# A change to a kernel

A Trainium2 kernel in Tile. Each change is traced through the code before it is run; then its result is given, and at the end why.

## The inputs

From the reference program:

~~~python
D_MODEL = 1024
BATCH = 1
SEQ = 1024
DEPTH = 1
DEC_BATCH = 1
DEC_SEQ = 64
PAST_LEN = 128
CHUNK = 64
SB_HEADS = 8
SB_HEAD_DIM = 128
SB_WIDTH = SB_HEADS * SB_HEAD_DIM
SB_BLOCK = 128
LRU_WIDTH = 1024
LRU_BLOCKS = 8
LRU_BLOCK_DIM = LRU_WIDTH // LRU_BLOCKS
CONV_WIDTH = 4
LRU_C = 8.0
MEM_TOKENS = 256
MEM_HEADS = 4
MEM_HEAD_DIM = 256
MEM_WIDTH = MEM_HEADS * MEM_HEAD_DIM
N_BRANCH = 3
FFN_HIDDEN = -(-8 * D_MODEL // (3 * 256)) * 256
IN_WIDTH = 3 * SB_WIDTH + 2 * LRU_WIDTH + MEM_WIDTH + N_BRANCH * D_MODEL
EPS = 1e-6
kernel_name = "stickbreak_rglru_memxattn_encoder_step"
~~~

The reference program's inputs, by name, type and shape:

~~~text
x_prompt: float32 [1, 1024, 1024]
x_sample: float32 [1, 64, 1024]
mem_prompt: float32 [1, 256, 1024]
cache_sb_k: float32 [1, 1, 8, 128, 128]
cache_sb_v: float32 [1, 1, 8, 128, 128]
state_conv: float32 [1, 1, 3, 1024]
state_lru_h: float32 [1, 1, 1024]
cache_mem_k: float32 [1, 1, 4, 256, 256]
cache_mem_v: float32 [1, 1, 4, 256, 256]
norm_mix_g: float32 [1, 1024]
w_in: float32 [1, 1024, 9216]
b_merge: float32 [1, 3072]
conv_w: float32 [1, 4, 1024]
conv_b: float32 [1, 1024]
lru_wa: float32 [1, 8, 128, 128]
lru_ba: float32 [1, 1024]
lru_wx: float32 [1, 8, 128, 128]
lru_bx: float32 [1, 1024]
lru_a_logit: float32 [1, 1024]
q_norm_g: float32 [1, 256]
k_norm_g: float32 [1, 256]
mem_norm_g: float32 [1, 1024]
w_mem_k: float32 [1, 1024, 1024]
w_mem_v: float32 [1, 1024, 1024]
w_br_sb: float32 [1, 1024, 1024]
w_br_lru: float32 [1, 1024, 1024]
w_br_mem: float32 [1, 1024, 1024]
w_out: float32 [1, 1024, 1024]
norm_ffn_g: float32 [1, 1024]
w_ffn_gate: float32 [1, 1024, 2816]
w_ffn_up: float32 [1, 1024, 2816]
w_ffn_down: float32 [1, 2816, 1024]
~~~

## The kernel

This version passes the check below. Parts that the changes do not touch are left out, as marked.

~~~python
import math
from contextlib import ExitStack
import concourse.bass as bass
import concourse.tile as tile
from concourse import mybir
from concourse._compat import with_exitstack
from concourse.masks import make_identity
F32 = mybir.dt.float32
F32R = mybir.dt.float32r
BF16 = mybir.dt.bfloat16
AF = mybir.ActivationFunctionType
ALU = mybir.AluOpType
PSUM = bass.MemoryType.PSUM
DRAM = bass.MemoryType.DRAM
P = 128
D = 1024
KT = D // P
SEQ = 1024
DSEQ = 64
T = SEQ + DSEQ
NTOK = 9
CH = ((0, 364), (364, 364), (728, 360))
PAST = 128
H = 8
MEM = 256
MH = 4
MHD = 256
# ... lines 28 to 31 left out
CQ, CK, CV, CXL, CGL, CQM, CGATE = 0, 1024, 2048, 3072, 4096, 5120, 6144
LT = 1092
LCH = ((0, 364), (364, 364), (728, 364))
LSEG = ((0, SEQ), (SEQ + 3, DSEQ))
@with_exitstack
def kernel_body(ctx: ExitStack, tc: tile.TileContext, x_prompt, x_sample, mem_prompt, cache_sb_k, cache_sb_v,
                      state_conv, state_lru_h, cache_mem_k, cache_mem_v, norm_mix_g, w_in, b_merge, conv_w, conv_b,
                      lru_wa, lru_ba, lru_wx, lru_bx, lru_a_logit, q_norm_g, k_norm_g, mem_norm_g, w_mem_k, w_mem_v,
                      w_br_sb, w_br_lru, w_br_mem, w_out, norm_ffn_g, w_ffn_gate, w_ffn_up, w_ffn_down,
                      y_prompt, y_sample, o_sbk_p, o_sbv_p, o_conv_p, o_h_p, o_mk, o_mv,
                      o_sbk_s, o_sbv_s, o_conv_s, o_h_s):
    nc = tc.nc
    V, S, G, TE = nc.vector, nc.scalar, nc.gpsimd, nc.tensor
    cst = ctx.enter_context(tc.tile_pool(name="cst", bufs=1))
# ... lines 46 to 51 stand in the diff
        (h_eng or S.copy)(h, src)
        (l_eng or V).tensor_sub(l, src, f32(h))
    def load_raw(src, name):
        k, n = src.shape[0] // P, src.shape[1]
        raw = wpl.tile([P, T], F32, tag="raw", name=name, bufs=RAWB)
        v = raw[:, : k * n].rearrange("p (k n) -> p k n", k=k)
# ... lines 58 to 63 stand in the diff
        wl = wpl.tile([P, KT, P], F32R, tag="wl", name=name + "l")
        split(wh[:, :nk], wl[:, :nk], v, l_eng=l_eng)
        return wh, wl
    def mm3(out, lh, ll, rh, rl, start, stop):
# ... lines 68 to 78 stand in the diff
    def rstd(pool, ss, width, name):
        r = pool.tile(list(ss.shape), F32, tag=name, name=name)
        V.tensor_scalar(r, ss, 1.0 / width, EPS, op0=ALU.mult, op1=ALU.add)
        G.tensor_tensor(r, r, mhalf[: ss.shape[0], : ss.shape[1]], op=ALU.pow)
        return r
    ident = cst.tile([P, P], F32, name="ident")
    make_identity(nc, ident)
    identb = cst.tile([P, P], BF16, name="identb")
    V.tensor_copy(identb, ident)
    mask = cst.tile([P, P], BF16, name="mask")
    G.memset(mask, 0.0)
    G.affine_select(mask, mask, pattern=[[-1, P]], compare_op=ALU.is_gt, fill=MASKED, base=0, channel_multiplier=1)
    ones1 = cst.tile([P, 1], F32, name="ones1")
    V.memset(ones1, 1.0)
    mhalf = cst.tile([P, 16], F32, name="mhalf")
# ... lines 94 to 99 stand in the diff
    PNM, PNF, PNE = 128, 136, 144
    clog = cst.tile([P, 8], F32, name="clog")
    nclog = cst.tile([P, 8], F32, name="nclog")
    with ExitStack() as c1:
        sb = c1.enter_context(tc.tile_pool(name="sb", bufs=2))
# ... lines 105 to 112 stand in the diff
        ptags = ("e", "e", "e", "kvf", "kvf")
        xts = []
        for t in range(NTOK):
            n = P if t < 8 else DSEQ
            xt = sb.tile([P, T], F32, tag=ptags[t % 5], name=f"x{t}", bufs=3 if ptags[t % 5] == "e" else 2)
            nc.sync.dma_start(xt[:n, :D], x_prompt[0, t * P:(t + 1) * P, :] if t < 8 else x_sample[0])
            xts.append((xt, n))
        pt = ps.tile([P, 2, 512], F32, tag="z", name="prt", bufs=2)
        TE.transpose(pt[:, 0, :24], pr2[:24, :], ident[:24, :24])
        V.tensor_copy(prm[:, PNM:], pt[:, 0, :24])
        for g in range(3):
            for t in range(3 * g, 3 * g + 3):
                xt, n = xts[t]
                junk = ps.tile([P, 2, 512], F32, tag="z", name="junk", bufs=2)
                S.activation(junk[:n].rearrange("p a b -> p (a b)"), xt[:n, :D], AF.Square,
                             accum_out=ssx[:n, t:t + 1])
                r = rstd(sb, ssx[:n, t:t + 1], D, "rx")
                V.tensor_scalar(xt[:n, :D], xt[:n, :D], r, None, op0=ALU.mult)
# ... lines 131 to 137 stand in the diff
                gk = prm[:, PNM + k:PNM + k + 1]
                S.activation(Ah[k][:, c0:c0 + w], p[:, :w], AF.Copy, scale=gk)
                V.scalar_tensor_tensor(Al[k][:, c0:c0 + w], p[:, :w], gk, f32(Ah[k][:, c0:c0 + w]),
                                       op0=ALU.mult, op1=ALU.subtract)
        for off, src in ((PB, b_merge[0]), (PCB, conv_b[0]), (PBA, lru_ba[0]), (PBX, lru_bx[0]),
                         (PAL, lru_a_logit[0]), (PSH, state_lru_h[0, 0]), (PQG, q_norm_g[0])):
            v = rows(src)
            nc.scalar.dma_start(pr1[off:off + v.shape[0], :], v)
        nc.scalar.dma_start(pr1[PCW:PCW + 32, :], conv_w[0].rearrange("w (r c) -> (w r) c", c=P))
        nc.scalar.dma_start(pr1[PSC:PSC + 24, :], state_conv[0, 0].rearrange("w (r c) -> (w r) c", c=P))
        pt = ps.tile([P, 512], F32, tag="tr", name="prt1")
        TE.transpose(pt[:, :122], pr1[:122, :], ident[:122, :122])
        V.tensor_copy(prm[:, :122], pt[:, :122])
        aTs_h = sb.tile([P, 2, 256], F32R, name="aTs_h", bufs=1)
        aTs_l = sb.tile([P, 2, 256], F32R, name="aTs_l", bufs=1)
        V.memset(f32(aTs_h), 0.0)
        V.memset(f32(aTs_l), 0.0)
        S.preload_act_table_set("natural_log_exp_and_others")
        X = (Ah, Al)
        inv = 1.0 / math.sqrt(P)
        def sb_proj(h):
            qh = sb.tile([P, T], F32R, tag="qh", name=f"qh{h}")
            ql = sb.tile([P, T], F32R, tag="ql", name=f"ql{h}")
            kh = sb.tile([P, 1280], F32R, tag="kh", name=f"kh{h}")
# ... lines 162 to 175 stand in the diff
                    n = P if g < 2 else DSEQ
                    p = ps.tile([P, 512], F32, tag="tr", name="kvt")
# ... lines 178 to 184 stand in the diff
                                          st.rearrange("p (t d) -> p t d", d=P))
                    else:
                        nc.sync.dma_start(out_s, st[:n, :P])
                    if dst is not None:
                        t0 = 4 * g if g < 2 else 9
                        dh = dst[0][:n, t0:t0 + m, :].rearrange("p t d -> p (t d)")
                        dl = dst[1][:n, t0:t0 + m, :].rearrange("p t d -> p (t d)")
                        split(dh, dl, st[:n, :m * P], l_eng=G)
            kf = sb.tile([P, T], F32, tag="kvf", name=f"kf{h}")
            def k_ev(ci, s, n, p):
                V.tensor_copy(kf[:, s:s + n], p)
                m = min(n, SEQ - s)
                split(kh[:, s:s + m], kl[:, s:s + m], kf[:, s:s + m], l_eng=G)
# ... lines 198 to 204 stand in the diff
            G.memset(f32(kh[:, 1216:]), 0.0)
            G.memset(f32(kl[:, 1216:]), 0.0)
            split(vh[:, 8, :], vl[:, 8, :], past[:, P:2 * P], l_eng=G)
# ... lines 208 to 214 stand in the diff
            ev = e if len(z.shape) == 2 else e.rearrange("p (a b) -> p a b", a=z.shape[1])
            S.activation(ev, z, AF.Abs)
            S.activation(e, e, AF.Exp, scale=-1.0)
            S.activation(e, e, AF.Ln, bias=1.0)
            V.scalar_tensor_tensor(ev, z, 0.0, ev, op0=ALU.max, op1=ALU.add)
            V.tensor_tensor_scan(e[:, ::-1], ones1[:n].to_broadcast([n, L]), e[:, ::-1], 0.0,
                                 op0=ALU.mult, op1=ALU.add)
            V.tensor_sub(ev, z, ev)
            S.activation(e, e, AF.Exp)
        def sb_attn(h, qkv):
            qh, ql, kh, kl, vh, vl = qkv
            def o_out(p, s, n):
                ot = sb.tile([P, 256], F32, tag="ot", name="ot")
                S.copy(ot[:, :n], p[:, :n])
                nc.sync.dma_start(o_scr[0][h][:, s:s + n], ot[:, :n])
            for pr in range(4):
                es = []
                for i in (2 * pr, 2 * pr + 1):
# ... lines 233 to 237 left out
                    for a in range(nh):
                        last = a == nh - 1
                        mm3(z[:, a, :wd], qh[:, d0:d0 + P], ql[:, d0:d0 + P], kh[:, a * wd:(a + 1) * wd],
                            kl[:, a * wd:(a + 1) * wd], True, not last)
                        if last:
# ... lines 243 to 246 left out
                av = ps.tile([P, 512], F32, tag="av", name="av")
                nkb = 2 * pr + 2
                for g0 in range(0, nkb, 4):
# ... lines 250 to 252 left out
                    for half in range(2):
                        n = min(gn, nkb - 1 + half - g0)
                        p = ps.tile([P, 4, P], F32, tag="tr", name="at")
                        for j in range(n):
                            kb = g0 + j
                            TE.transpose(p[:, j, :], es[half][:, kb * P:(kb + 1) * P], ident)
                        cs = slice(half * P, half * P + P)
                        split(ah[:, :n, cs], al[:, :n, cs], p[:, :n, :])
                        if n < gn:
                            G.memset(f32(ah[:, n, cs]), 0.0)
                            G.memset(f32(al[:, n, cs]), 0.0)
                    for j in range(gn):
                        kb = g0 + j
                        mm3(av[:, :256], vh[:, kb, :], vl[:, kb, :], ah[:, j, :], al[:, j, :], kb == 0, kb == nkb - 1)
                o_out(av, pr * 256, 256)
            z = ps.tile([P, 2, 512], F32, tag="z", name="zs", bufs=2)
            zs = z[:DSEQ, 0, :256]
            mm3(zs, qh[:, SEQ:T], ql[:, SEQ:T], kh[:, SEQ:], kl[:, SEQ:], True, False)
            TE.matmul(z[:DSEQ, 0, P:256], identb[:DSEQ, :DSEQ], mask[:DSEQ, :], start=False, stop=True)
            e = sb.tile([P, T], F32, tag="e", name="es", bufs=3)
            break_weights(e[:DSEQ, :256], zs, DSEQ, 256)
            p = ps.tile([P, 512], F32, tag="tr", name="ats")
            TE.transpose(p[:, :DSEQ], e[:DSEQ, :P], ident[:DSEQ, :DSEQ])
            TE.transpose(p[:DSEQ, P:P + DSEQ], e[:DSEQ, P:P + DSEQ], ident[:DSEQ, :DSEQ])
            split(aTs_h[:, 0, :DSEQ], aTs_l[:, 0, :DSEQ], p[:, :DSEQ])
            split(aTs_h[:DSEQ, 1, :DSEQ], aTs_l[:DSEQ, 1, :DSEQ], p[:DSEQ, P:P + DSEQ])
            av = ps.tile([P, 512], F32, tag="av", name="avs")
            mm3(av[:, :256], vh[:, 8, :], vl[:, 8, :], aTs_h[:, 0, :], aTs_l[:, 0, :], True, False)
            mm3(av[:, :256], vh[:DSEQ, 9, :], vl[:DSEQ, 9, :], aTs_h[:DSEQ, 1, :], aTs_l[:DSEQ, 1, :], False, True)
            o_out(av, SEQ, DSEQ)
        cur = sb_proj(0)
        for h in range(H):
            nxt = None
# ... lines 286 to 291 stand in the diff
        ps = c2.enter_context(tc.tile_pool(name="ps2", bufs=1, space=PSUM))
        al = prm[:, PAL:PAL + 8]
        t1 = lp.tile([P, 8], F32, name="sp1", bufs=1)
        t2 = lp.tile([P, 8], F32, name="sp2", bufs=1)
        t3 = lp.tile([P, 8], F32, name="sp3", bufs=1)
        S.activation(t1, al, AF.Abs)
        S.activation(t1, t1, AF.Exp, scale=-1.0)
        V.tensor_scalar(t2, t1, 2.0, None, op0=ALU.add)
# ... lines 300 to 303 left out
        for m in (15, 13, 11, 9, 7, 5, 3, 1):
            V.tensor_mul(t3, t3, t2)
            V.tensor_scalar(t3, t3, 1.0 / m, None, op0=ALU.add)
        V.scalar_tensor_tensor(t1, t1, 2.0, t3, op0=ALU.mult, op1=ALU.mult)
        V.tensor_scalar(t2, al, -1.0, 0.0, op0=ALU.mult, op1=ALU.max)
        V.tensor_add(t1, t1, t2)
        V.tensor_scalar(clog, t1, LRU_C, None, op0=ALU.mult)
        V.tensor_scalar(nclog, t1, -LRU_C, None, op0=ALU.mult)
        gwh, gwl = [], []
        for nm, src in (("wa", lru_wa), ("wx", lru_wx)):
            raw = wpl.tile([P, T], F32, tag="raw", name=nm + "r", bufs=RAWB)
            rv = raw[:, :D].rearrange("p (k n) -> p k n", k=KT)
            nc.sync.dma_start(rv, src[0].rearrange("b p e -> p b e"))
            a = lp.tile([P, KT, P], F32R, name=nm + "h", bufs=1)
            b = lp.tile([P, KT, P], F32R, name=nm + "l", bufs=1)
            split(a, b, rv)
            gwh.append(a)
            gwl.append(b)
        tail = lp.tile([P, 8, KT], F32, name="tail", bufs=1)
        for n in range(KT):
            col = lambda o: prm[:, o + n:o + n + 1]
            xl = lp.tile([P, LT + 3], F32, tag="xl", name=f"xl{n}")
            G.memset(xl[:, 0:3], 0.0)
            G.memset(xl[:, LT + 2:], 0.0)
            G.tensor_copy(xl[:, SEQ + 3:SEQ + 6], prm[:, PSC + n:PSC + 24:8])
            def x_ev(ci, s, m, p):
                a = min(m, SEQ - s)
                V.tensor_copy(xl[:, 3 + s:3 + s + a], p[:, :a])
# ... lines 332 to 338 stand in the diff
            G.memset(gl[:, SEQ:SEQ + 3], 0.0)
            G.memset(gl[:, LT - 1:], 0.0)
            def g_ev(ci, s, m, p):
                a = min(m, SEQ - s)
                S.activation(gl[:, s:s + a], p[:, :a], AF.Gelu_apprx_tanh)
# ... lines 344 to 350 stand in the diff
                V.scalar_tensor_tensor(xc, xl[:, i:i + LT], prm[:, PCW + 8 * i + n:PCW + 8 * i + n + 1], xc,
                                       op0=ALU.mult, op1=ALU.add)
            xh = lp.tile([P, LT], F32R, tag="xh", name=f"xh{n}", bufs=1)
            xr = lp.tile([P, LT], F32R, tag="xr", name=f"xr{n}", bufs=1)
            split(xh, xr, xc)
            rg = lp.tile([P, LT], F32, tag="rg", name=f"rg{n}", bufs=1)
            ig = lp.tile([P, LT], F32, tag="ig", name=f"ig{n}")
            for gi, (dst, bo) in enumerate(((rg, PBA), (ig, PBX))):
                for s, m in LCH:
                    p = ps.tile([P, 512], F32, tag="gt", name="gt", bufs=3)
                    mm3(p[:, :m], gwh[gi][:, n, :], gwl[gi][:, n, :], xh[:, s:s + m], xr[:, s:s + m], True, True)
                    S.activation(dst[:, s:s + m], p[:, :m], AF.Sigmoid, bias=col(bo))
# ... lines 363 to 365 left out
            S.activation(th, rg, AF.Tanh, scale=clog[:, n:n + 1])
            S.activation(aa, rg, AF.Exp, scale=nclog[:, n:n + 1])
            G.tensor_mul(a2, aa, aa)
            G.tensor_mul(ig, ig, xc)
            V.scalar_tensor_tensor(th, a2, 1.0, th, op0=ALU.add, op1=ALU.mult)
            S.activation(th, th, AF.Sqrt)
            V.tensor_mul(th, th, ig)
            hh = lp.tile([P, LT], F32, tag="a2", name=f"hh{n}", bufs=1)
            for gi, (s, m) in enumerate(LSEG):
                init = 0.0 if gi == 0 else col(PSH)
                V.tensor_tensor_scan(hh[:, s:s + m], aa[:, s:s + m], th[:, s:s + m], init, op0=ALU.mult, op1=ALU.add)
                G.tensor_copy(tail[:, 6 + gi, n:n + 1], hh[:, s + m - 1:s + m])
# ... lines 378 to 383 stand in the diff
        V.tensor_copy(to, p[:64, :P])
        for dst, a, b in ((o_conv_p[0, 0].rearrange("w (r c) -> (w r) c", c=P), 0, 24),
                          (o_conv_s[0, 0].rearrange("w (r c) -> (w r) c", c=P), 24, 48),
                          (o_h_p[0, 0].rearrange("(r c) -> r c", c=P), 48, 56),
# ... lines 388 to 395 stand in the diff
            for a in range(2):
# ... lines 397 to 403 stand in the diff
        nc.sync.dma_start(gkr, k_norm_g)
        G.partition_broadcast(gkb, gkr)
        mTh = mk.tile([P, KT, MEM], F32R, name="mTh", bufs=1)
        mTl = mk.tile([P, KT, MEM], F32R, name="mTl", bufs=1)
        mts = []
        for t in range(2):
            mt = mk.tile([P, D], F32, tag="mt", name=f"mt{t}")
            nc.sync.dma_start(mt, mem_prompt[0, t * P:(t + 1) * P, :])
            jk = mk.tile([P, D], F32, tag="jk", name=f"jk{t}", bufs=1)
            ss = mk.tile([P, 1], F32, tag="ss", name="ssm", bufs=4)
            S.activation(jk, mt, AF.Square, accum_out=ss)
            r = rstd(mk, ss, D, "rm")
            V.tensor_scalar(mt, mt, r, None, op0=ALU.mult)
            mts.append(mt)
        for k in range(KT):
            p = ps.tile([P, 512], F32, tag="tr", name="mtp", bufs=2)
            for t in range(2):
                TE.transpose(p[:, t * P:(t + 1) * P], mts[t][:, k * P:(k + 1) * P], ident)
            gk = prm[:, PNE + k:PNE + k + 1]
# ... lines 423 to 429 stand in the diff
            return p[:n, :MHD]
        def sq_sum(pool, p, n):
            jk = pool.tile([P, MHD], F32, tag="jk2", name="jk2", bufs=1)
            ss = pool.tile([P, 1], F32, tag="ss", name="ssk", bufs=4)
            S.activation(jk[:n], p, AF.Square, accum_out=ss[:n])
            return rstd(pool, ss[:n], MHD, "rk")
        mTh_k = [mTh[:, k, :] for k in range(KT)]
        mTl_k = [mTl[:, k, :] for k in range(KT)]
        for m in range(MH):
            w = load_w2(w_mem_k[0, :, m * MHD:(m + 1) * MHD], f"wmk{m}")
            for t in range(2):
                p = tok_proj(w, mTh_k, mTl_k, t * P, P)
                r = sq_sum(mk, p, P)
                ko = mk.tile([P, MHD], F32, tag="ko", name="ko", bufs=3)
                V.scalar_tensor_tensor(ko, p, r, gkb, op0=ALU.mult, op1=ALU.mult)
                nc.sync.dma_start(o_mk[0, 0, m, t * P:(t + 1) * P, :], ko)
            w = load_w2(w_mem_v[0, :, m * MHD:(m + 1) * MHD], f"wmv{m}")
            for t in range(2):
                p = tok_proj(w, mTh_k, mTl_k, t * P, P)
# ... lines 449 to 454 stand in the diff
        pTs_l = mp.tile([P, 2, 256], F32R, name="pTs_l", bufs=1)
        V.memset(f32(pTs_h), 0.0)
        V.memset(f32(pTs_l), 0.0)
        isq = 1.0 / math.sqrt(MHD)
        def mem_kv(src_k, src_v, nm):
            raw = wpl.tile([P, T], F32, tag="raw", name=nm + "raw", bufs=RAWB)
            raw = raw[:, :D].rearrange("p (t d) -> p t d", d=MHD)
            nc.sync.dma_start(raw[:, 0:2, :], src_k.rearrange("(t p) d -> p t d", p=P))
            nc.sync.dma_start(raw[:, 2:4, :], src_v.rearrange("(t p) d -> p t d", p=P))
            kh = mp.tile([P, 2, MEM], F32R, tag="kth" + nm[0], name=nm + "kh")
            kl = mp.tile([P, 2, MEM], F32R, tag="ktl" + nm[0], name=nm + "kl")
            vh = mp.tile([P, 2, MHD], F32R, tag="vth" + nm[0], name=nm + "vh")
            vl = mp.tile([P, 2, MHD], F32R, tag="vtl" + nm[0], name=nm + "vl")
            p = ps.tile([P, 2, MEM], F32, tag="tr", name="ktp", bufs=2)
            for c in range(2):
                for t in range(2):
                    TE.transpose(p[:, c, t * P:(t + 1) * P], raw[:, t, c * P:(c + 1) * P], ident)
            for c in range(2):
                gq = prm[:, PQG + c:PQG + c + 1]
                S.activation(kh[:, c, :], p[:, c, :], AF.Copy, scale=gq)
# ... lines 475 to 484 stand in the diff
                kh, kl, vh, vl = kvp if g < 2 else kvs
                if g < 2:
                    pTh = mp.tile([P, 2, 512], F32R, tag="pth", name="pth")
                    pTl = mp.tile([P, 2, 512], F32R, tag="ptl", name="ptl")
                else:
# ... lines 490 to 515 stand in the diff
                    for c in range(2):
                        TE.transpose(pt[:, c * P:c * P + n], pe[:n, c * P:(c + 1) * P], ident[:n, :n])
                    pv = pt[:, :2 * P].rearrange("p (c t) -> p c t", c=2)[:, :, :n]
# ... lines 519 to 525 stand in the diff
                    ot = mp.tile([P, 512], F32, tag="omt", name="omt")
# ... lines 527 to 588 stand in the diff
                if g < 2:
                    for j in range(4):
                        TE.transpose(p[:, j * P:(j + 1) * P], rv[:, 4 * g + j, :], ident)
                else:
                    TE.transpose(p[:, :DSEQ], rs, ident[:DSEQ, :DSEQ])
                n = 512 if g < 2 else DSEQ
                S.copy(mg[f][:, g * 512:g * 512 + n], p[:, :n])
            gk = prm[:, PNF + f:PNF + f + 1]
            def ev(ci, s, n, p):
                d = mg[f][:, s:s + n]
                V.tensor_add(d, d, p)
                S.activation(Bh[f][:, s:s + n], d, AF.Copy, scale=gk)
                V.scalar_tensor_tensor(Bl[f][:, s:s + n], d, gk, f32(Bh[f][:, s:s + n]),
                                       op0=ALU.mult, op1=ALU.subtract)
# ... lines 603 to 612 stand in the diff
            TE.matmul(stp[:n, t:t + 1], ssq[:, t * P:t * P + n], ones1, start=True, stop=True)
        st = cst.tile([P, NTOK], F32, name="st")
        V.memset(st, 1.0)
# ... lines 616 to 623 stand in the diff
            for j in range(4 if g < 2 else 1):
                t = 4 * g + j
                n = P if g < 2 else DSEQ
                TE.transpose(p[:, j * P:j * P + n], rt[:n, t:t + 1].to_broadcast([n, P]), ident[:n, :n])
# ... lines 628 to 642 stand in the diff
            hh = act.tile([P, T], F32R, tag=f"Ah{j % 6}", name=f"hh{j}")
# ... lines 644 to 655 stand in the diff
            for j in js:
                ffn_up(j, sil)
                if j + 1 < NH:
                    sil = ffn_gate(j + 1)
            fin = gi == len(groups) - 1
            Xg = ([hid_h[j] for j in js], [hid_l[j] for j in js])
            for f in range(KT):
# ... lines 663 to 669 stand in the diff
                        n = P if g < 2 else DSEQ
                        p = ps.tile([P, 512], F32, tag="tr", name="ytp", bufs=2)
# ... lines 672 to 678 stand in the diff
                            nc.sync.dma_start(y_prompt[0, g * 512:(g + 1) * 512, fs].rearrange("(t p) n -> p t n", p=P),
                                              yt[:, :512].rearrange("p (t n) -> p t n", n=P))
                        else:
                            nc.sync.dma_start(y_sample[0, :, fs], yt[:n, :P])
_INS = ["x_prompt", "x_sample", "mem_prompt", "cache_sb_k", "cache_sb_v", "state_conv", "state_lru_h", "cache_mem_k",
        "cache_mem_v", "norm_mix_g", "w_in", "b_merge", "conv_w", "conv_b", "lru_wa", "lru_ba", "lru_wx", "lru_bx",
        "lru_a_logit", "q_norm_g", "k_norm_g", "mem_norm_g", "w_mem_k", "w_mem_v", "w_br_sb", "w_br_lru", "w_br_mem",
        "w_out", "norm_ffn_g", "w_ffn_gate", "w_ffn_up", "w_ffn_down"]
_OUTS = [((1, SEQ, D), "float32"), ((1, DSEQ, D), "float32"),
         ((1, 1, H, SEQ, P), "float32"), ((1, 1, H, SEQ, P), "float32"),
         ((1, 1, 3, D), "float32"), ((1, 1, D), "float32"),
         ((1, 1, MH, MEM, MHD), "float32"), ((1, 1, MH, MEM, MHD), "float32"),
         ((1, 1, H, DSEQ, P), "float32"), ((1, 1, H, DSEQ, P), "float32"),
         ((1, 1, 3, D), "float32"), ((1, 1, D), "float32")]
def kernel(**inputs):
# ... lines 694 to 698 left out
    for name in _INS:
        a = np.ascontiguousarray(inputs[name])
        arrays[f"in_{name}_dram"] = a
        args.append(nc.dram_tensor(f"in_{name}_dram", a.shape, mybir.dt.from_np(a.dtype), kind="ExternalInput").ap())
    for i, (shape, dtype) in enumerate(_OUTS):
        args.append(nc.dram_tensor(f"out_{i}_dram", shape, mybir.dt.from_np(np.dtype(dtype)),
# ... lines 705 to 709 left out
~~~

## The check

Each version is built for the chip and then run in the instruction-level simulator with its race detector on. The run must end, and the outputs must be finite and agree with the reference within bounds. A version can fail by a data race, a semaphore race, a deadlock, NaN or inf, wrong values, a read of memory that it has not written, or a refusal by the build. The simulator fills memory that was never written with NaN and refuses most reads of bytes that still belong to an earlier tile. Tile gives a tile its slot at its first write; tiles of one tag take their slots in the order in which the code first writes them, while other ready work may be reordered; a deadlock over slots is found when the kernel is built. The race detector takes semaphore waits and drains, with what follows from them, as order. Queue order serves between TensorE's matmuls and transposes, except in the row-tile case below; on another engine it does not order a compute instruction's write after an earlier compute instruction's read, whatever the distance. It also counts as data races, when nothing orders them, two engines on one PSUM bank and 32-partition quadrant, reads included; two matmuls from different row tiles of one tiling mode into one bank and quadrant; and two Pool instructions in which different Q7 cores both read or both write the same 16 partitions, the cores being counted from each operand's start partition. A wait on an engine's compute instruction covers its earlier compute instructions. Most reads of SBUF or PSUM bytes last written under another tensor's name are refused, padding included.

## Change 1, to the kernel above

~~~diff
--- before.py
+++ after.py
@@ -46,6 +46,7 @@
     act = ctx.enter_context(tc.tile_pool(name="act", bufs=1))
     wpl = ctx.enter_context(tc.tile_pool(name="wpl", bufs=2))
     drm = ctx.enter_context(tc.tile_pool(name="drm", bufs=1, space=DRAM))
+    psm = ctx.enter_context(tc.tile_pool(name="psm", bufs=2, space=PSUM))
     def f32(t):
         return t.bitcast(F32)
     def split(h, l, src, h_eng=None, l_eng=None):
@@ -58,6 +59,10 @@
         nc.sync.dma_start(v, src.rearrange("(k p) n -> p k n", p=P))
         return v
     RAWB = 3
+    GATES_SB = (1, 1, 1, 1, 1, 1, 1, 2)
+    GATES_LRU = (0, 1, 0, 1, 0, 1, 0, 2)
+    GATES_MK = 3
+    GATES_MEM = (1, 1, 1, 3)
     def load_w(src, name, nk=KT, l_eng=None):
         v = load_raw(src, name + "r")
         wh = wpl.tile([P, KT, P], F32R, tag="wh", name=name + "h")
@@ -68,11 +73,11 @@
         TE.matmul(out, lh, rh, start=start, stop=False)
         TE.matmul(out, lh, rl, start=False, stop=False)
         TE.matmul(out, ll, rh, start=False, stop=stop)
-    def proj(ps, w, X, evac, nk=KT, chunks=CH, bufs=None):
+    def proj(w, X, evac, nk=KT, ps=None, bufs=2):
         wh, wl = w
         Xh, Xl = X
-        for ci, (s, n) in enumerate(chunks):
-            p = ps.tile([P, 512], F32, tag="mm", name="mm", bufs=bufs)
+        for ci, (s, n) in enumerate(CH):
+            p = (ps or psm).tile([P, 512], F32, tag="mm", name="mm", bufs=bufs)
             for k in range(nk):
                 mm3(p[:, :n], wh[:, k, :], wl[:, k, :], Xh[k][:, s:s + n], Xl[k][:, s:s + n], k == 0, k == nk - 1)
             evac(ci, s, n, p[:, :n])
@@ -94,6 +99,17 @@
     V.memset(mhalf, -0.5)
     Ah = [act.tile([P, T], F32R, name=f"Ah{k}", tag=f"Ah{k}") for k in range(KT)]
     Al = [act.tile([P, T], F32R, name=f"Al{k}", tag=f"Al{k}") for k in range(KT)]
+    gates_left = [(b, f) for b in range(3) for f in range(KT)]
+    def gate_tiles(count, eng=None):
+        for _ in range(min(count, len(gates_left))):
+            b, f = gates_left.pop(0)
+            def ev(ci, s, n, p):
+                st = wpl.tile([P, 512], F32, tag="stg", name="gst", bufs=3)
+                V.tensor_scalar(st[:, :n], p, prm[:, PB + 8 * b + f:PB + 8 * b + f + 1], None, op0=ALU.add)
+                nc.sync.dma_start(g_scr[b][f][:, s:s + n], st[:, :n])
+            c0 = CGATE + b * D + f * P
+            proj(load_w(w_in[0, :, c0:c0 + P], f"wg{b}{f}", l_eng=eng), (Ah, Al), ev)
+    g_scr = [[drm.tile([P, T], F32, name=f"g{b}_{k}") for k in range(KT)] for b in range(3)]
     o_scr = [[drm.tile([P, T], F32, name=f"o{b}_{k}") for k in range(KT)] for b in range(3)]
     prm = cst.tile([P, 152], F32, name="prm")
     PB, PCW, PCB, PBA, PBX, PAL, PSC, PSH, PQG = 0, 24, 56, 64, 72, 80, 88, 112, 120
@@ -105,8 +121,8 @@
         ps = c1.enter_context(tc.tile_pool(name="ps1", bufs=1, space=PSUM))
         def rows(src):
             return src.rearrange("(r c) -> r c", c=P)
-        pr1 = sb.tile([P, P], F32, tag="stg", name="pr1", bufs=3)
-        pr2 = sb.tile([P, P], F32, tag="stg", name="pr2", bufs=3)
+        pr1 = sb.tile([P, P], F32, name="pr1", bufs=1)
+        pr2 = sb.tile([P, P], F32, name="pr2", bufs=1)
         for off, src in ((PNM, norm_mix_g[0]), (PNF, norm_ffn_g[0]), (PNE, mem_norm_g[0])):
             nc.scalar.dma_start(pr2[off - P:off - P + 8, :], rows(src))
         ssx = sb.tile([P, NTOK], F32, name="ssx", bufs=1)
@@ -131,7 +147,7 @@
             c0 = g * 384
             w = min(384, T - c0)
             for k in range(KT):
-                p = ps.tile([P, 512], F32, tag="mm", name="xp", bufs=2)
+                p = psm.tile([P, 512], F32, tag="mm", name="xp")
                 for j in range(3):
                     xt, n = xts[3 * g + j]
                     TE.transpose(p[:, j * P:j * P + n], xt[:n, k * P:(k + 1) * P], ident[:n, :n])
@@ -162,14 +178,14 @@
             kl = sb.tile([P, 1280], F32R, tag="kl", name=f"kl{h}")
             vh = sb.tile([P, 10, P], F32R, tag="vh", name=f"vh{h}")
             vl = sb.tile([P, 10, P], F32R, tag="vl", name=f"vl{h}")
-            past = sb.tile([P, 512], F32, tag="stg", name=f"past{h}", bufs=3)
+            past = wpl.tile([P, 512], F32, tag="stg", name=f"past{h}", bufs=3)
             nc.sync.dma_start(past[:, :P], cache_sb_k[0, 0, h])
             nc.sync.dma_start(past[:, P:2 * P], cache_sb_v[0, 0, h])
             def q_ev(ci, s, n, p):
                 S.activation(qh[:, s:s + n], p, AF.Copy, scale=inv)
                 V.scalar_tensor_tensor(ql[:, s:s + n], p, inv, f32(qh[:, s:s + n]), op0=ALU.mult, op1=ALU.subtract)
             w = load_w(w_in[0, :, CQ + h * P:CQ + (h + 1) * P], f"wq{h}", l_eng=G)
-            proj(ps, w, X, q_ev, bufs=2)
+            proj(w, X, q_ev)
             def kv_tokens(src, out_p, out_s, dst=None):
                 for g in range(3):
                     m = 4 if g < 2 else 1
@@ -178,7 +194,7 @@
                     for j in range(m):
                         t = 4 * g + j
                         TE.transpose(p[:n, j * P:(j + 1) * P], src[:, t * P:t * P + n], ident)
-                    st = sb.tile([P, 512], F32, tag="stg", name="kvs", bufs=3)
+                    st = wpl.tile([P, 512], F32, tag="stg", name="kvs", bufs=3)
                     V.tensor_copy(st[:n, :m * P], p[:n, :m * P])
                     if g < 2:
                         nc.sync.dma_start(out_p[g * 512:(g + 1) * 512, :].rearrange("(t p) d -> p t d", p=P),
@@ -198,7 +214,7 @@
                 if m < n:
                     split(kh[:, 1152:1216], kl[:, 1152:1216], kf[:, SEQ:T], l_eng=G)
             w = load_w(w_in[0, :, CK + h * P:CK + (h + 1) * P], f"wk{h}", l_eng=G)
-            proj(ps, w, X, k_ev, bufs=2)
+            proj(w, X, k_ev)
             p = ps.tile([P, 512], F32, tag="tr", name="pkt")
             TE.transpose(p[:, :P], past[:, :P], ident)
             split(kh[:, SEQ:SEQ + PAST], kl[:, SEQ:SEQ + PAST], p[:, :P])
@@ -208,7 +224,7 @@
             kv_tokens(kf, o_sbk_p[0, 0, h], o_sbk_s[0, 0, h])
             vf = sb.tile([P, T], F32, tag="kvf", name=f"vf{h}")
             w = load_w(w_in[0, :, CV + h * P:CV + (h + 1) * P], f"wv{h}", l_eng=G)
-            proj(ps, w, X, lambda ci, s, n, p: V.tensor_copy(vf[:, s:s + n], p), bufs=2)
+            proj(w, X, lambda ci, s, n, p: V.tensor_copy(vf[:, s:s + n], p))
             kv_tokens(vf, o_sbv_p[0, 0, h], o_sbv_s[0, 0, h], dst=(vh, vl))
             return qh, ql, kh, kl, vh, vl
         def break_weights(e, z, n, L):
@@ -286,6 +302,7 @@
             sb_attn(h, cur)
             if h + 1 < H:
                 nxt = sb_proj(h + 1)
+            gate_tiles(GATES_SB[h], G)
             cur = nxt
     with ExitStack() as c2:
         lp = c2.enter_context(tc.tile_pool(name="lp", bufs=2))
@@ -332,7 +349,7 @@
                 if a < m:
                     V.tensor_copy(xl[:, SEQ + 6:SEQ + 6 + DSEQ], p[:, a:m])
             w = load_w(w_in[0, :, CXL + n * P:CXL + (n + 1) * P], f"wxl{n}")
-            proj(ps, w, (Ah, Al), x_ev, bufs=4)
+            proj(w, (Ah, Al), x_ev, ps=ps, bufs=3)
             G.tensor_copy(tail[:, 0:3, n], xl[:, SEQ:SEQ + 3])
             G.tensor_copy(tail[:, 3:6, n], xl[:, SEQ + 3 + DSEQ:SEQ + 6 + DSEQ])
             gl = lp.tile([P, LT], F32, tag="gl", name=f"gl{n}")
@@ -344,7 +361,7 @@
                 if a < m:
                     S.activation(gl[:, SEQ + 3:SEQ + 3 + DSEQ], p[:, a:m], AF.Gelu_apprx_tanh)
             w = load_w(w_in[0, :, CGL + n * P:CGL + (n + 1) * P], f"wgl{n}")
-            proj(ps, w, (Ah, Al), g_ev, bufs=4)
+            proj(w, (Ah, Al), g_ev, ps=ps, bufs=3)
             xc = lp.tile([P, LT], F32, tag="xc", name=f"xc{n}")
             V.tensor_scalar(xc, xl[:, :LT], prm[:, PCW + n:PCW + n + 1], col(PCB), op0=ALU.mult, op1=ALU.add)
             for i in range(1, 4):
@@ -378,6 +395,7 @@
                 V.tensor_mul(gl[:, s:s + m], gl[:, s:s + m], hh[:, s:s + m])
             nc.sync.dma_start(o_scr[1][n][:, :SEQ], gl[:, :SEQ])
             nc.sync.dma_start(o_scr[1][n][:, SEQ:], gl[:, SEQ + 3:SEQ + 3 + DSEQ])
+            gate_tiles(GATES_LRU[n])
         p = ps.tile([P, 512], F32, tag="gt", name="tt", bufs=3)
         TE.transpose(p[:64, :P], tail.rearrange("p a b -> p (a b)"), ident)
         to = lp.tile([64, P], F32, name="to", bufs=1)
@@ -388,8 +406,9 @@
                           (o_h_s[0, 0].rearrange("(r c) -> r c", c=P), 56, 64)):
             nc.sync.dma_start(dst, to[a:b, :])
     with ExitStack() as c3:
-        wp2 = c3.enter_context(tc.tile_pool(name="wp2", bufs=2))
         ps = c3.enter_context(tc.tile_pool(name="ps3", bufs=1, space=PSUM))
+        c3a = ExitStack()
+        wp2 = c3a.enter_context(tc.tile_pool(name="wp2", bufs=2))
         def load_w2(src, name):
             wh = wp2.tile([P, KT, MHD], F32R, tag="w2h", name=name + "h")
             wl = wp2.tile([P, KT, MHD], F32R, tag="w2l", name=name + "l")
@@ -397,7 +416,6 @@
                 raw = load_raw(src[a * 512:(a + 1) * 512, :], f"{name}r{a}")
                 split(wh[:, 4 * a:4 * a + 4, :], wl[:, 4 * a:4 * a + 4, :], raw)
             return wh, wl
-        c3a = ExitStack()
         mk = c3a.enter_context(tc.tile_pool(name="mk", bufs=2))
         gkb = mk.tile([P, MHD], F32, name="gkb", bufs=1)
         gkr = mk.tile([1, MHD], F32, name="gkr", bufs=1)
@@ -423,7 +441,7 @@
             S.activation(mTh[:, k, :], p[:, :MEM], AF.Copy, scale=gk)
             V.scalar_tensor_tensor(mTl[:, k, :], p[:, :MEM], gk, f32(mTh[:, k, :]), op0=ALU.mult, op1=ALU.subtract)
         def tok_proj(w, lh, ll, c0, n):
-            p = ps.tile([P, 512], F32, tag="mm", name="mm3", bufs=3)
+            p = psm.tile([P, 512], F32, tag="mm", name="mm3")
             for k in range(KT):
                 cs = slice(c0, c0 + n)
                 mm3(p[:n, :MHD], lh[k][:, cs], ll[k][:, cs], w[0][:, k, :], w[1][:, k, :], k == 0, k == KT - 1)
@@ -449,6 +467,7 @@
                 vo = mk.tile([P, MHD], F32, tag="ko", name="vo", bufs=3)
                 V.tensor_copy(vo, p)
                 nc.sync.dma_start(o_mv[0, 0, m, t * P:(t + 1) * P, :], vo)
+        gate_tiles(GATES_MK)
         c3a.close()
         mp = c3.enter_context(tc.tile_pool(name="mp", bufs=2))
         pTs_h = mp.tile([P, 2, 256], F32R, name="pTs_h", bufs=1)
@@ -475,10 +494,39 @@
                 V.scalar_tensor_tensor(kl[:, c, :], p[:, c, :], gq, f32(kh[:, c, :]), op0=ALU.mult, op1=ALU.subtract)
             split(vh, vl, raw[:, 2:4, :], l_eng=G)
             return kh, kl, vh, vl
-        for m in range(MH):
+        def q_proj(m):
+            qh, ql = [], []
+            sq = mp.tile([P, T], F32, tag="sq", name=f"sq{m}", bufs=1)
+            for c in range(2):
+                h = mp.tile([P, T], F32R, tag=f"qh{c}", name=f"qh{m}{c}")
+                l = mp.tile([P, T], F32R, tag=f"ql{c}", name=f"ql{m}{c}")
+                qh.append(h)
+                ql.append(l)
+                def ev(ci, s, n, p):
+                    split(h[:, s:s + n], l[:, s:s + n], p)
+                    if c == 0:
+                        S.activation(sq[:, s:s + n], p, AF.Square)
+                    else:
+                        t = mp.tile([P, 364], F32, tag="sqt", name="sqt")
+                        S.activation(t[:, :n], p, AF.Square)
+                        G.tensor_add(sq[:, s:s + n], sq[:, s:s + n], t[:, :n])
+                c0 = CQM + m * MHD + c * P
+                proj(load_w(w_in[0, :, c0:c0 + P], f"wqm{m}{c}"), (Ah, Al), ev)
+            p = ps.tile([P, 512], F32, tag="av", name="ssq", bufs=2)
+            for t in range(NTOK):
+                n = P if t < 8 else DSEQ
+                TE.matmul(p[:n, t:t + 1], sq[:, t * P:t * P + n], ones1, start=True, stop=True)
+            ss = mp.tile([P, NTOK], F32, tag="ssq", name="ssq_s")
+            V.memset(ss, 1.0)
+            V.tensor_copy(ss[:, :8], p[:, :8])
+            V.tensor_copy(ss[:DSEQ, 8:9], p[:DSEQ, 8:9])
+            ri = rstd(mp, ss, MHD, "ri")
+            V.tensor_scalar(ri, ri, isq, None, op0=ALU.mult)
             kvp = mem_kv(o_mk[0, 0, m], o_mv[0, 0, m], f"p{m}")
             kvs = mem_kv(cache_mem_k[0, 0, m], cache_mem_v[0, 0, m], f"s{m}")
-            w = load_w2(w_in[0, :, CQM + m * MHD:CQM + (m + 1) * MHD], f"wqm{m}")
+            return qh, ql, ri, kvp, kvs
+        def mem_attn(m, qk):
+            qh, ql, ri, kvp, kvs = qk
             for g in range(3):
                 nt = 4 if g < 2 else 1
                 n = P if g < 2 else DSEQ
@@ -490,26 +538,17 @@
                     pTh, pTl = pTs_h, pTs_l
                 for j in range(nt):
                     t = 4 * g + j
-                    p = tok_proj(w, Ah, Al, t * P, n)
-                    r = sq_sum(mp, p, n)
-                    qn = mp.tile([P, MHD], F32, tag="qn", name="qn", bufs=3)
-                    V.tensor_scalar(qn[:n], p, r, None, op0=ALU.mult)
-                    pt = ps.tile([P, 512], F32, tag="tr", name="qtp", bufs=2)
+                    sc = ps.tile([P, 512], F32, tag="sc", name="sc", bufs=2)
+                    ts = slice(t * P, t * P + n)
                     for c in range(2):
-                        TE.transpose(pt[:, c * P:c * P + n], qn[:n, c * P:(c + 1) * P], ident[:n, :n])
-                    qth = mp.tile([P, 2, P], F32R, tag="qth", name="qth", bufs=3)
-                    qtl = mp.tile([P, 2, P], F32R, tag="qtl", name="qtl", bufs=3)
-                    pv = pt[:, :2 * P].rearrange("p (c t) -> p c t", c=2)[:, :, :n]
-                    split(qth[:, :, :n], qtl[:, :, :n], pv)
-                    sc = ps.tile([P, 512], F32, tag="sc", name="sc", bufs=2)
-                    for c in range(2):
-                        mm3(sc[:n, :MEM], qth[:, c, :n], qtl[:, c, :n], kh[:, c, :], kl[:, c, :], c == 0, c == 1)
+                        mm3(sc[:n, :MEM], qh[c][:, ts], ql[c][:, ts], kh[:, c, :], kl[:, c, :], c == 0, c == 1)
                     mx = mp.tile([P, 1], F32, tag="mx", name="mx", bufs=4)
                     V.reduce_max(mx[:n], sc[:n, :MEM], axis=mybir.AxisListType.X)
-                    V.tensor_scalar(mx[:n], mx[:n], -isq, None, op0=ALU.mult)
-                    pe = mp.tile([P, MEM], F32, tag="pe", name="pe", bufs=3)
+                    rt = ri[:n, t:t + 1]
+                    V.tensor_scalar(mx[:n], mx[:n], rt, -1.0, op0=ALU.mult, op1=ALU.mult)
+                    pe = mp.tile([P, MEM], F32, tag="pe", name="pe", bufs=4)
                     sm = mp.tile([P, 1], F32, tag="sm", name="sm", bufs=4)
-                    S.activation(pe[:n], sc[:n, :MEM], AF.Exp, bias=mx[:n], scale=isq, accum_out=sm[:n])
+                    S.activation(pe[:n], sc[:n, :MEM], AF.Exp, bias=mx[:n], scale=rt, accum_out=sm[:n])
                     V.reciprocal(sm[:n], sm[:n])
                     V.tensor_scalar(pe[:n], pe[:n], sm[:n], None, op0=ALU.mult)
                     pt = ps.tile([P, 512], F32, tag="tr", name="ptp", bufs=2)
@@ -519,7 +558,7 @@
                     split(pTh[:, :, j * P:j * P + n], pTl[:, :, j * P:j * P + n], pv)
                 wd = 512 if g < 2 else 256
                 for c in range(2):
-                    av = ps.tile([P, 512], F32, tag="av", name="avm")
+                    av = ps.tile([P, 512], F32, tag="av", name="avm", bufs=2)
                     for kb in range(2):
                         cs = slice(c * P, (c + 1) * P)
                         mm3(av[:, :wd], vh[:, kb, cs], vl[:, kb, cs], pTh[:, kb, :wd], pTl[:, kb, :wd], kb == 0, kb == 1)
@@ -527,62 +566,60 @@
                     nw = 512 if g < 2 else DSEQ
                     S.copy(ot[:, :nw], av[:, :nw])
                     nc.sync.dma_start(o_scr[2][2 * m + c][:, g * 512:g * 512 + nw], ot[:, :nw])
+        cur = q_proj(0)
+        for m in range(MH):
+            mem_attn(m, cur)
+            if m + 1 < MH:
+                cur = q_proj(m + 1)
+            gate_tiles(GATES_MEM[m])
     with ExitStack() as c4:
         bp = c4.enter_context(tc.tile_pool(name="bp", bufs=1))
-        c4a = ExitStack()
-        sg = c4a.enter_context(tc.tile_pool(name="sg", bufs=5))
         ps = c4.enter_context(tc.tile_pool(name="ps4", bufs=1, space=PSUM))
-        MMB = 6
+        def proj4(w, X, evac, nk=KT):
+            proj(w, X, evac, nk=nk, ps=ps, bufs=4)
         Bh = [bp.tile([P, T], F32R, name=f"Bh{k}") for k in range(KT)]
         Bl = [bp.tile([P, T], F32R, name=f"Bl{k}") for k in range(KT)]
         mg = [bp.tile([P, T], F32, name=f"mg{k}") for k in range(KT)]
-        def load_B(b):
+        def act_tiles(nm):
+            return [[act.tile([P, T], F32R, tag=f"A{x}{k}", name=f"{nm}{x}{k}") for k in range(KT)] for x in "hl"]
+        def load_branch(b, X):
             for k in range(KT):
                 raw = wpl.tile([P, T], F32, tag="raw", name=f"ob{b}{k}", bufs=RAWB)
                 nc.sync.dma_start(raw, o_scr[b][k])
-                split(Bh[k], Bl[k], raw)
-        gates = {}
-        def gate(b, f):
-            sigs = []
+                split(X[0][k], X[1][k], raw)
+        def branch(b, f, wsrc, X, done=None):
             def ev(ci, s, n, p):
-                st = sg.tile([P, 364], F32, tag="sig", name="sig")
-                S.activation(st[:, :n], p, AF.Sigmoid, bias=prm[:, PB + 8 * b + f:PB + 8 * b + f + 1])
-                sigs.append(st)
-            c0 = CGATE + b * D + f * P
-            proj(ps, load_w(w_in[0, :, c0:c0 + P], f"wg{b}{f}"), (Ah, Al), ev, bufs=MMB)
-            gates[b, f] = sigs
-        def branch(b, f, wsrc, last):
-            sigs = gates.pop((b, f))
-            def ev(ci, s, n, p):
-                st = sigs[ci]
+                st = wpl.tile([P, 512], F32, tag="stg", name="sig", bufs=3)
+                nc.sync.dma_start(st[:, :n], g_scr[b][f][:, s:s + n])
+                S.activation(st[:, :n], st[:, :n], AF.Sigmoid)
                 dst = mg[f][:, s:s + n]
                 if b == 0:
                     V.tensor_mul(dst, st[:, :n], p)
-                    return
-                V.tensor_mul(st[:, :n], st[:, :n], p)
-                G.tensor_add(dst, dst, st[:, :n])
-            proj(ps, load_w(wsrc[0, :, f * P:(f + 1) * P], f"wb{b}{f}"), (Bh, Bl), ev, bufs=MMB)
-        order = [(b, f) for b in range(3) for f in range(KT)]
-        gate(*order[0])
-        load_B(0)
-        for i, (b, f) in enumerate(order):
-            if i + 1 < len(order):
-                gate(*order[i + 1])
-            branch(b, f, (w_br_sb, w_br_lru, w_br_mem)[b], b == 2)
-            if f == KT - 1 and b < 2:
-                load_B(b + 1)
+                else:
+                    V.tensor_mul(st[:, :n], st[:, :n], p)
+                    G.tensor_add(dst, dst, st[:, :n])
+                if done:
+                    split(done[0][f][:, s:s + n], done[1][f][:, s:s + n], dst)
+            proj4(load_w(wsrc[0, :, f * P:(f + 1) * P], f"wb{b}{f}"), X, ev)
+        XB = (Bh, Bl)
+        load_branch(0, XB)
+        X1 = act_tiles("x1")
+        load_branch(1, X1)
         for f in range(KT):
-            for s, n in CH:
-                split(Ah[f][:, s:s + n], Al[f][:, s:s + n], mg[f][:, s:s + n])
-        c4a.close()
-        c4b = ExitStack()
-        sg = c4b.enter_context(tc.tile_pool(name="sgb", bufs=1))
-        ssq = sg.tile([P, T], F32, name="ssq", bufs=1)
+            branch(0, f, w_br_sb, XB)
+        XB2 = XB
+        load_branch(2, XB2)
+        for f in range(KT):
+            branch(1, f, w_br_lru, X1)
+        XM = act_tiles("xm")
+        for f in range(KT):
+            branch(2, f, w_br_mem, XB2, done=XM)
+        ssq = wpl.tile([P, T], F32, tag="raw", name="ssq", bufs=RAWB)
         for f in range(KT):
             raw = wpl.tile([P, T], F32, tag="raw", name=f"xr{f}", bufs=RAWB)
             rv = raw[:, :D].rearrange("p (t n) -> p t n", n=P)
             nc.sync.dma_start(rv, x_prompt[0, :, f * P:(f + 1) * P].rearrange("(t p) n -> p t n", p=P))
-            rs = sg.tile([DSEQ, P], F32, tag="xrs", name=f"xrs{f}")
+            rs = wpl.tile([P, 512], F32, tag="stg", name=f"xrs{f}", bufs=3)[:DSEQ, :P]
             nc.sync.dma_start(rs, x_sample[0, :, f * P:(f + 1) * P])
             for g in range(3):
                 p = ps.tile([P, 512], F32, tag="tr", name="xtp", bufs=2)
@@ -603,10 +640,10 @@
                 if f == 0:
                     G.tensor_mul(ssq[:, s:s + n], d, d)
                 else:
-                    sq = sg.tile([P, 364], F32, tag="sq", name="sq")
+                    sq = wpl.tile([P, 512], F32, tag="stg", name="sq", bufs=3)
                     G.tensor_mul(sq[:, :n], d, d)
                     G.tensor_add(ssq[:, s:s + n], ssq[:, s:s + n], sq[:, :n])
-            proj(ps, load_w(w_out[0, :, f * P:(f + 1) * P], f"wo{f}"), (Ah, Al), ev, bufs=MMB)
+            proj4(load_w(w_out[0, :, f * P:(f + 1) * P], f"wo{f}"), XM, ev)
         stp = ps.tile([P, 512], F32, tag="tr", name="stp", bufs=2)
         for t in range(NTOK):
             n = P if t < 8 else DSEQ
@@ -616,8 +653,6 @@
         V.tensor_copy(st[:, :8], stp[:, :8])
         V.tensor_copy(st[:DSEQ, 8:9], stp[:DSEQ, 8:9])
         rt = rstd(cst, st, D, "rt")
-        c4b.close()
-        sg = c4.enter_context(tc.tile_pool(name="sgc", bufs=4))
         R = act.tile([P, T], F32, tag="Ah7", name="R")
         for g in range(3):
             p = ps.tile([P, 512], F32, tag="tr", name="rbp", bufs=2)
@@ -628,15 +663,14 @@
             n = 512 if g < 2 else DSEQ
             V.tensor_copy(R[:, g * 512:g * 512 + n], p[:, :n])
         def ffn_gate(j):
-            sil = []
+            sil = act.tile([P, T], F32, tag=("Ah6", "Al6")[j % 2], name=f"sil{j}")
             def ev(ci, s, n, p):
-                t = sg.tile([P, 364], F32, tag="sig", name="sil")
-                V.tensor_mul(t[:, :n], p, R[:, s:s + n])
-                S.activation(t[:, :n], t[:, :n], AF.Silu)
-                sil.append(t)
-            proj(ps, load_w(w_ffn_gate[0, :, j * P:(j + 1) * P], f"fg{j}"), (Bh, Bl), ev, bufs=MMB)
+                t = sil[:, s:s + n]
+                V.tensor_mul(t, p, R[:, s:s + n])
+                S.activation(t, t, AF.Silu)
+            proj4(load_w(w_ffn_gate[0, :, j * P:(j + 1) * P], f"fg{j}"), (Bh, Bl), ev)
             return sil
-        us = [act.tile([P, T], F32, tag=tg, name="us" + tg) for tg in ("Ah6", "Al6", "Al7")]
+        ut = act.tile([P, T], F32, tag="Al7", name="ut")
         NH = FFN // P
         hid_h, hid_l = {}, {}
         def ffn_up(j, sil):
@@ -644,12 +678,12 @@
             hl = act.tile([P, T], F32R, tag=f"Al{j % 6}", name=f"hl{j}")
             hid_h[j], hid_l[j] = hh, hl
             def ev(ci, s, n, p):
-                t = sil[ci][:, :n]
-                u = us[ci][:, :n]
+                t = sil[:, s:s + n]
+                u = ut[:, s:s + n]
                 V.tensor_mul(u, p, R[:, s:s + n])
                 G.tensor_mul(u, u, t)
                 split(hh[:, s:s + n], hl[:, s:s + n], u)
-            proj(ps, load_w(w_ffn_up[0, :, j * P:(j + 1) * P], f"fu{j}"), (Bh, Bl), ev, bufs=MMB)
+            proj4(load_w(w_ffn_up[0, :, j * P:(j + 1) * P], f"fu{j}"), (Bh, Bl), ev)
         groups = [list(range(0, 6)), list(range(6, 12)), list(range(12, 18)), list(range(18, 22))]
         sil = ffn_gate(0)
         for gi, js in enumerate(groups):
@@ -663,7 +697,7 @@
                 def ev(ci, s, n, p):
                     V.tensor_add(mg[f][:, s:s + n], mg[f][:, s:s + n], p)
                 w = load_w(w_ffn_down[0, js[0] * P:(js[-1] + 1) * P, f * P:(f + 1) * P], f"fd{gi}{f}", nk=len(js))
-                proj(ps, w, Xg, ev, nk=len(js), bufs=MMB)
+                proj4(w, Xg, ev, nk=len(js))
                 if fin:
                     for g in range(3):
                         m = 4 if g < 2 else 1
@@ -672,7 +706,7 @@
                         for q in range(m):
                             t = 4 * g + q
                             TE.transpose(p[:n, q * P:(q + 1) * P], mg[f][:, t * P:t * P + n], ident)
-                        yt = wpl.tile([P, T], F32, tag="raw", name="yt", bufs=RAWB)
+                        yt = act.tile([P, T], F32, tag=("Ah6", "Al6", "Al7")[g], name="yt")
                         S.copy(yt[:n, :m * P], p[:n, :m * P])
                         fs = slice(f * P, (f + 1) * P)
                         if g < 2:
~~~

### Trace

1. The diff, in order:
   - New PSUM pool `psm`, bufs=2.
   - Gate count tables `GATES_SB`, `GATES_LRU`, `GATES_MK`, `GATES_MEM`.
   - `proj` takes its PSUM tile from `ps or psm`, tag "mm".
   - `gates_left` (24 pairs), `gate_tiles`, DRAM tiles `g_scr[3][8]`.
   - `pr1`/`pr2` get their own slots; tag "stg" moves from `sb` to `wpl`, 3 slots of 2 KiB.
   - `xp` and the head projections use `psm`; `gate_tiles(GATES_SB[h], G)`.
   - The LRU projections use `ps` with bufs=3; `gate_tiles(GATES_LRU[n])`.
   - `wp2` moves into `c3a`; `tok_proj` uses `psm`; `gate_tiles(GATES_MK)`.
   - `q_proj`/`mem_attn`: q comes out transposed, with its rstd folded into the softmax scale; `av` gets bufs=2; `gate_tiles(GATES_MEM[m])`.
   - c4: `sg` pools and in-place `gate` removed; `branch` loads `g_scr`; `X1`, `XM` in the act tags; `ssq` in "raw"; `xrs`, `sq` in "stg".
   - FFN: `sil` in Ah6/Al6, `ut` in Al7, `yt` in Ah6/Al6/Al7.

2. PSUM banks. `psm` holds 2 throughout. c1: "z" is [P,2,512] F32, 2 banks times 2 slots = 4, "tr" 1, "av" 1, total 8. c2: "mm" 3, "gt" 3, total 8. c3: "tr" 2, "sc" 2, "av" 2, total 8. c4: "mm" 4, "tr" 2, total 8. The Trainium skill's PSUM page gives 8 banks per partition; each phase fits exactly.

3. SBUF in c4. act 16 x 4352 = 69632. bp 24 x 4352 = 104448. wpl: raw 13056, wh and wl 16384, stg 6144, together 35584. cst about 1920 (ident 512, identb 256, mask 256, prm 608, the rest small). Sum 211584, against about 208 KiB. The old code held 29440 + 69632 + 104448 + 1920 + 5 x 1472 = 212800, so this phase shrinks. Nothing printed exceeds the space.

4. Tag "stg": can its holders block one another? `past{h}` is written at the start of `sb_proj` and last read by `split(vh[:, 8, :], vl[:, 8, :], past[:, P:2 * P], l_eng=G)`, before the first `kvs`. `gate_tiles` runs after `sb_proj(h + 1)` returns. In c4, `xrs{f}` is read by its transpose before the three `sq` tiles of the same f. At most one long holder exists among 3 slots, so no cycle forms.

5. Tag "raw" with `ssq`. First writes run xr0, wo0's raw, then `ssq` in the f=0 evacuation. From f=1 on, two slots are left for the later raws: the one that xr0's transposes freed, and the one that wo0's split freed. `ssq` is last read by the `stp` matmuls, and later raws need only the two free slots. This closes.

6. Act tags. `X1` is first written after the last projection that reads `Ah`/`Al` in c3. `XM[0][f]` is first written in branch 2, after every branch 1 matmul has read `X1` in code order. `load_branch(2, XB2)` rewrites Bh/Bl after branch 0's reads; Tile tracks that write-after-read. `sil0` sits in Ah6 and `sil1` in Al6; `sil2` takes Ah6 after `ffn_up(0, sil)` has read `sil0`. In the last group `sil20` and `sil21` and `ut` are all read before the `yt` tiles of the same tags. Hidden tiles use indices 0 to 5 only. No overlap.

7. `q_proj` numerics. `h`, `l`, `c`, `sq` are bound late, but `proj` calls `ev` before the loop advances. c=0 writes the square over 364, 364 and 360 columns, and c=1 adds from `sqt`. The nine matmuls fill p[:,0:8] and p[:64,8]; the two copies read only those, and the memset covers the rest of `ss`. `ri` becomes rstd times isq, positive, so max of the scaled scores is scaled max: bias = -rt*mx and scale = rt match. Pool operands here are SBUF (`sq`, `t`), and both scalar operands of the `mx` op are one pointer and one immediate. Legal and equivalent.

8. Who writes `g_scr[b][f]`? The only writer is `nc.sync.dma_start(g_scr[b][f][:, s:s + n], st[:, :n])` inside `gate_tiles`, which pops from the front of `gates_left`. The list has 3 x 8 = 24 pairs.
   - SB: (1,1,1,1,1,1,1,2) sums to 9. h=0 pops (0,0); h=7 pops (0,7) and (1,0).
   - LRU: (0,1,0,1,0,1,0,2) sums to 5. Pops (1,1), (1,2), (1,3), (1,4), (1,5). Running total 14.
   - MK: 3. Pops (1,6), (1,7), (2,0). Running total 17.
   - MEM: (1,1,1,3) sums to 6. Pops (2,1), (2,2), (2,3), then (2,4), (2,5), (2,6). Running total 23.
   One pair, (2,7), stays in the list.

9. Does anything drain the remainder? `min(count, len(gates_left))` only caps a call. `gate_tiles` is a new name, so its callers all stand in the diff: four sites, counted above. The old `gate(*order[i + 1])` that computed every gate in c4 is deleted. No left-out line can call a function that did not exist before.

10. The read. `for f in range(KT): branch(2, f, w_br_mem, XB2, done=XM)` reaches f=7, where `nc.sync.dma_start(st[:, :n], g_scr[b][f][:, s:s + n])` reads `g_scr[2][7][:, 0:364]`. That DRAM tile has no writer at all, so no slot came from a first write and no bytes of its own exist. Were the read let through, sigmoid would take NaN or foreign bytes into `mg[7]` and every `y`. The read itself comes before any arithmetic on it.

11. The remaining exchanges: each chunk's `st` goes DMA, sigmoid, `V.tensor_mul`, then Pool add into `dst`, then `split`; all are tracked tiles. The PSUM reads by ScalarE and VectorE of one bank in `q_proj`'s `ev` are serialised by Tile's bank tracking.

12. Weighing: banks, slots and numerics hold on the printed lines. The gate counts sum to 23 against 24 tiles, and the missing tile is read on every schedule. The forecast is a read of never-written memory at branch 2, f=7; a NaN in the outputs would be only its consequence, and a build-time refusal of the same read is the lesser alternative.

Verdict before the run: it reads memory that it has not written, or goes out of bounds (chance of passing: 3 in 100).

### Result

The version produced NaN or inf.

~~~text
NonfiniteError: g2_7_124 has 46592 nan elements, 100%
~~~

## Trying a fix

Step 8 found it: the counts sum to 23, so pair (2,7) is never popped. The message's `g2_7_124` is `g_scr[2][7]`; 46592 = 128 x 364 is the first chunk that `branch(2, 7, ...)` reads, wholly unwritten. A 24th pop is needed; adding it last leaves all earlier ones in place.

~~~diff
--- before.py
+++ after.py
@@ -63,5 +63,5 @@
     GATES_LRU = (0, 1, 0, 1, 0, 1, 0, 2)
     GATES_MK = 3
-    GATES_MEM = (1, 1, 1, 3)
+    GATES_MEM = (1, 1, 1, 4)
     def load_w(src, name, nk=KT, l_eng=None):
         v = load_raw(src, name + "r")
~~~

The counts now sum to 9 + 5 + 3 + 7 = 24, so the last call after `mem_attn(3, cur)` also writes all three chunks of `g_scr[2][7]`, while `Ah`/`Al` still hold the input and before `X1` takes their slots. No tile or pool is added, so SBUF and PSUM totals stay as they were. The remaining risk is a fault in the new FFN tags or the end of c4, which the NaN stop may have hidden; traced by code order, they close. Chance of passing: 90 in 100.

The patched version passed the check.

The run confirms that the one missing pop was the whole fault for this check: the c4 and FFN lines the forecast doubted also passed in the simulator; the patched version was not run on a chip. The patch cures the fault, since the last tile is now really computed. It gives up nothing of the change. The entry need not be the last: one more pop in `GATES_SB`, `GATES_LRU` or `GATES_MK` would fill the sum too.

## Why change 1 failed

The rule, from the code: `gate_tiles` is the only writer of `g_scr`, one tile per pair popped, so its counts must sum to at least the 3 x 8 = 24 tiles that `branch` later reads. Before the change there was no such table: `gate(*order[0])` and then the loop over `order` called `gate` for every pair.

A chip would be harmed too, by the code alone: the gate's projection is never computed, so the sigmoid takes whatever the DRAM holds and `mg[7]`, then `y_prompt` and `y_sample`, come out wrong (not run).

The trace in hindsight. The cause was found in steps 8 to 10. The form of the failure was misjudged.

Step 10, "no bytes of its own exist", is false: the message names the tile itself and counts its NaN elements. Step 12, "The forecast is a read of never-written memory", and the verdict name the wrong form: the run reports NaN, on that tensor and not on an output. That a NaN in the outputs would follow from the read is not wrong.

Step 11, "then Pool add into `dst`, then `split`", is false for b = 0, which has no Pool add, and `split` runs only for b = 2. Step 9 says that `gate(*order[i + 1])` computed every gate; the first pair came from `gate(*order[0])`, which the diff deletes too, so its conclusion stands.

Step 3 left the c1 total open, resting on left-out `ah`/`al` lines, and summed neither c2 nor c3; the patched version, which passed with only one number changed, settles that the build finds space.

To carry over. Where a change spreads the production of scratch tiles over hand-written count tables, add the counts, compare with the number of tiles later read, and check whether anything drains the remainder.
